# A change to a kernel

A Trainium2 kernel in raw Bass. Each change is traced through the code before it is run; then its result is given, and at the end why.

## The inputs

From the reference program:

~~~python
D_MODEL = 1024
BATCH = 1
SEQ = 256
DEPTH = 2
HEAD_DIM = 64
BLOCK = 128
A_Q_HEADS = 8
A_KV_HEADS = 2
A_GROUP = A_Q_HEADS // A_KV_HEADS
A_WINDOW = 128
B_HEADS = 8
C_HEADS = 16
C_PATTERNS = ((128, 1), (512, 4), (2048, 16))
MEM_LEN = 256
X_HEADS = 4
X_HEAD_DIM = D_MODEL // X_HEADS
D_FF = 2816
RMS_EPS = 1e-6
A_Q_W = A_Q_HEADS * HEAD_DIM
A_KV_W = A_KV_HEADS * HEAD_DIM
B_W = B_HEADS * HEAD_DIM
EVEN_IN = A_Q_W + 2 * A_KV_W + 3 * B_W
EVEN_MIX = A_Q_W + B_W
ODD_IN = 3 * C_HEADS * HEAD_DIM
ODD_MIX = C_HEADS * HEAD_DIM
EPS = 1e-6
A_HEADS = 8
A_DHEAD = 64
A_QK = A_HEADS * 2 * A_DHEAD
A_V = A_HEADS * 2 * A_DHEAD
Q_BLOCK = 128
M_HEADS = 8
M_DQK = 64
M_DV = 128
M_QK = M_HEADS * M_DQK
M_V = M_HEADS * M_DV
CONV_K = 4
CHUNK = 64
F_BIAS_OFFSET = 3.0
FFN_SCALE = 0.5
SPLIT_SIZES = [A_QK, A_QK, A_V, M_QK, M_QK, M_V, M_V, M_HEADS, M_HEADS, 2 * D_MODEL]
SPLIT_IDX = [int(v) for v in np.cumsum(SPLIT_SIZES)[:-1]]
C_IN = int(sum(SPLIT_SIZES))
def setup_inputs(seed=0):
    out = dict(first_inputs(seed))
    for name, value in second_inputs(seed + 1).items():
        if name != "x":
            out[name + "_2"] = value
    return out
def setup_inputs(seed=0):
    import zlib
    import numpy as np
    out = dict(_drawn_inputs(seed))
    spreads = {}
    factors = {'ffn1_norm': 2.839,
     'ev_q_gain': 8.0,
     'ev_k_gain': 8.0,
     'od_q_gain': 8.0,
     'od_k_gain': 8.0,
     'xa_norm': 8.0,
     'xa_mem_norm': 7.409,
     'xa_q_gain': 8.0,
     'xa_k_gain': 8.0,
     'ffn2_norm': 3.619,
     'attn_lam_q1_2': 34.71,
     'conv_b_2': 32.739,
     'igate_b_2': 200.0,
     'gate_b_2': 64.0,
     'ffn2_norm_post_2': 19.989,
     'ev_sinks': 8.0,
     'ffn1_norm_pre_2': 8.0,
     'ffn1_norm_post_2': 8.0,
     'mix_norm_pre_2': 5.994,
     'attn_lam_q2_2': 7.668,
     'attn_lam_k2_2': 8.0,
     'attn_norm_w_2': 8.0,
     'fgate_b_2': 4.374,
     'mlstm_norm_w_2': 8.0,
     'mix_norm_post_2': 8.0,
     'ffn2_norm_pre_2': 5.098}
    for name, (base, spread) in spreads.items():
        noise = np.random.default_rng([zlib.crc32(name.encode()), seed]).standard_normal(out[name].shape)
        drawn = base * np.exp(spread * noise) if base else spread * noise
        out[name] = __import__('jax').numpy.asarray(drawn.astype(out[name].dtype))
    for name, factor in factors.items():
        out[name] = (out[name] * factor).astype(out[name].dtype)
    return out
~~~

## The kernel

This version passes the check below. Parts that the changes do not touch are left out, as marked.

~~~python
import math
from contextlib import ExitStack
import numpy as np
import concourse.bass as bass
from concourse import mybir
F32 = mybir.dt.float32
F32R = mybir.dt.float32r
ALU = mybir.AluOpType
ACT = mybir.ActivationFunctionType
AX = mybir.AxisListType
P = 128
D = 1024
T = 256
C = D // P
DFF = 2816
FJ = DFF // P
HD = 64
# ... lines 18 to 20 left out
RAW = 4
RING = 6
AHEAD = 4
FFN_TILES = 3 * FJ
# ... lines 25 to 27 left out
TILES = {"ffn": FFN_TILES, "even": 13 + 6 + 8, "odd": 16 + 8 + 8, "xa": 8 + 8 + 8 + 8, "mix": 49 + 16 + 24}
# ... lines 29 to 45 left out
VEC, NVEC = vec_columns()
# ... lines 47 to 53 left out
CON, NCON = const_columns()
# ... lines 55 to 76 left out
    both = [np.ascontiguousarray(np.concatenate(b, 1).astype(np.float32)) for b in (biasa, biasc)]
# ... lines 78 to 88 left out
    def next(self, sem, k=1):
        self.count[sem] = self.count.get(sem, 0) + k
        return self.count[sem]
    def so_far(self, sem):
        return self.count.get(sem, 0)
def build(nc, stream_d, x_d, mem_d, vec_d, con_d, biasa_d, biasc_d, heads_d, out_d, stages=STAGES):
    total = sum(TILES[s] for s, _ in stages)
    with ExitStack() as ctx:
        def sb(name, shape, dt=F32):
            return ctx.enter_context(nc.sbuf_tensor(name, shape, dt))
        def sem(name):
            return ctx.enter_context(nc.semaphore(name))
# ... lines 101 to 115 left out
        sq = score[:, :, :, :].rearrange("p a b (c t) -> p (a b c) t", t=T)
        pt = sb("pt", [P, 2, 2 * T])
        rt = sb("rt", [P, 2, T])
# ... lines 119 to 122 left out
        hmid = sb("hmid", [P, 2, T])
        sb("gap_w", [P, 12])
        w_hi = sb("w_hi", [P, RING, D], F32R)
        w_lo = sb("w_lo", [P, RING, D], F32R)
# ... lines 127 to 145 left out
        bank = [ctx.enter_context(nc.psum_tensor(f"bank{i}", [P, 512], F32)) for i in range(8)]
        W_BANKS = (5, 7)
        STAT = 6
# ... lines 149 to 153 left out
        ones = con[:, CON["ones"]:CON["ones"] + P]
# ... lines 155 to 163 left out
        def acc(c):
            return bank[c // 2][:, (c % 2) * T:(c % 2 + 1) * T]
        raw_loaded = [sem(f"raw_loaded{i}") for i in range(RAW)]
        hi_split, lo_split, tile_mm, acc_done = sem("hi_split"), sem("lo_split"), sem("tile_mm"), sem("acc_done")
        gate_read, up_read, first_scaled = sem("gate_read"), sem("up_read"), sem("first_scaled")
        silu_done, hmul_done, hhi_done, hlo_done = sem("silu_done"), sem("hmul_done"), sem("hhi_done"), sem("hlo_done")
        x_ready, sq_made, sq_first, sq_second = sem("x_ready"), sem("sq_made"), sem("sq_first"), sem("sq_second")
        ss_ready, root_ready, rstd_ready = sem("ss_ready"), sem("root_ready"), sem("rstd_ready")
        norm_hi, norm_lo, mem_hi, mem_lo = sem("norm_hi"), sem("norm_lo"), sem("mem_hi"), sem("mem_lo")
# ... lines 173 to 176 left out
        s_mm, max_done, exp_done, recip_done = sem("s_mm"), sem("max_done"), sem("exp_done"), sem("recip_done")
        p_ready, a_part, a_ready = sem("p_ready"), sem("a_part"), sem("a_ready")
        tr_done, pt_ready = sem("tr_done"), sem("pt_ready")
        o_done, o_hi, o_lo, o_out = sem("o_done"), sem("o_hi"), sem("o_lo"), sem("o_out")
        zb_mm, bounded, tb_ready, sp_ready = sem("zb_mm"), sem("bounded"), sem("tb_ready"), sem("sp_ready")
        af_mm, ex_ready = sem("af_mm"), sem("ex_ready")
        g_x, g_sp, g_rows, gcol_mm, gcol_ready = (sem("g_x"), sem("g_sp"), sem("g_rows"), sem("gcol_mm"),
                                                  sem("gcol_ready"))
        conv_ready, silu_qk = sem("conv_ready"), sem("silu_qk")
        mb_mm, st_mm, d_ready, wt_ready, eb_ready = (sem("mb_mm"), sem("st_mm"), sem("d_ready"), sem("wt_ready"),
                                                     sem("eb_ready"))
        pm_ready, nd_mm, hm_ready = sem("pm_ready"), sem("nd_mm"), sem("hm_ready")
# ... lines 189 to 194 stand in the diff
        mem_loaded, bias_loaded = sem("mem_loaded"), sem("bias_loaded")
        act_step, dve_step, pool_step, out_done = sem("act_step"), sem("dve_step"), sem("pool_step"), sem("out_done")
        def groups_of(kind):
            if kind == "even":
                return [dict(maps=[([t], [4], slice(HD * m, HD * m + HD), t + 4 * m) for m in range(2)],
                             outs=[(m, HD * m, HD, HD * m, 0) for m in range(2)], dst=[t]) for t in range(4)]
            if kind == "odd":
                return [dict(maps=[([t], [8 + t], slice(HD * m, HD * m + HD), 2 * t + m) for m in range(2)],
                             outs=[(m, P * t + HD * m, HD, HD * m, 0) for m in range(2)], dst=[t]) for t in range(8)]
            if kind == "xa":
                return [dict(maps=[([8 + 2 * h, 9 + 2 * h], [2 * h, 2 * h + 1], slice(0, P), None)],
                             outs=[(0, T * h + P * m, P, 0, T * m) for m in range(2)], dst=[2 * h, 2 * h + 1])
                        for h in range(4)]
            return [dict(maps=[([h], [8 + h], slice(HD * m, HD * m + HD), None) for m in range(2)],
                         outs=[(0, P * h, P, 0, 0)], dst=[h]) for h in range(8)]
        T_BANK, O_BANK = 4, 6
        TAIL_BANK = 1
        COL_BANK = 3
        bias_tile = {"even": 13, "odd": 16}
        def bias_of(kind, i):
            if kind == "mix":
                return causal
            first = bias_tile[kind]
# ... lines 218 to 238 left out
        def spread_banks(name, i):
            if (name, i) == ("lstm", 3):
                return (STAT, 0)
# ... lines 242 to 247 stand in the diff
            def hn(name, i, a, b):
                return ("hn", name, i, layer, a, b)
            def w(k, *where):
                return ("w", "a", "x", k, *where)
            def start(*tiles):
                return ("trio", "a", "x", tiles, (T_BANK, 0, 2) if kind == "xa" else None)
# ... lines 254 to 260 stand in the diff
                        ("mem",), vh(1, 0), hb("evq", (0, 0, 1), (1, 2, 3)), vh(1, 1), hb("evk", (0, 4, 4)), ("stat", "m"),
                        vh(2, 0), ("col", "m"), ("att",), vh(2, 1)]
            if kind == "odd":
# ... lines 264 to 283 left out
                    + [w(k) for k in range(4, 12)] + [("att",)] + [w(k) for k in range(12, 16)] + [("v", "a", "x", v, i) for i in range(4)])
        def between(kind, layer):
# ... lines 286 to 298 stand in the diff
        def lstm_between(h, layer):
            def diff(kind, i):
# ... lines 301 to 326 left out
        def _(sp):
# ... lines 328 to 335 left out
            rounds = (total - RAW) // RAW
# ... lines 337 to 348 left out
        def _(pe):
# ... lines 350 to 354 left out
            evac_of = {}
            v_of = {}
# ... lines 357 to 362 stand in the diff
            rescaled = [False]
            def mm(out, lhsT, rhs, start, stop, shared=False):
                return nc.tensor.matmul(out, lhsT, rhs, start=start, stop=stop, skip_group_check=shared)
            def wait_split(n):
                pe.wait_ge(hi_split, n + 1)
                pe.wait_ge(lo_split, n + 1)
            def w_tile(n, slot, out, hi, lo, ready=None):
                wait_split(n)
                for c in range(C):
                    if ready:
                        ready(c)
                    wh, wl = w_hi[:, slot, c * P:(c + 1) * P], w_lo[:, slot, c * P:(c + 1) * P]
# ... lines 375 to 377 left out
                return last.then_inc(tile_mm, 1)
            def w_bank(read_by, count):
                k = turn[0] % 2
                turn[0] += 1
                if last_read[k]:
# ... lines 383 to 388 stand in the diff
                hi, lo = act_of[buf]
                ready = fresh.pop(buf)
                for i in range(3):
                    wait_split(n + i)
                    evac_of[tiles[i]] = t.next(w_evac)
# ... lines 394 to 400 stand in the diff
                        wh, wl = w_hi[:, slot, c * P:(c + 1) * P], w_lo[:, slot, c * P:(c + 1) * P]
                        mm(outs[i][:, 0:T], wh, hi[:, c, :], c == 0, False)
                        mm(outs[i][:, 0:T], wh, lo[:, c, :], False, False)
                        last = mm(outs[i][:, 0:T], wl, hi[:, c, :], False, c == C - 1)
                        if c == C - 1:
                            last.then_inc(tile_mm, 1)
                at[0] += 3
            def w_next(buf, read_by, where=None):
                if where is None:
                    out = w_bank(read_by, 1)
                else:
                    out = bank[where]
# ... lines 413 to 419 stand in the diff
                hi, lo = act_of[buf]
                assert buf not in fresh
                wait_split(at[0])
# ... lines 423 to 431 stand in the diff
                last.then_inc(tile_mm, 1)
                at[0] += 1
            def sum_squares(stat=STAT):
                if t.next(root_ready) > 1:
                    pe.wait_ge(root_ready, t.so_far(root_ready) - 1)
                if rescaled[0]:
                    pe.wait_ge(sq_second, t.next(sq_second))
                    mm(bank[stat][:, 0:T], ones, sq[:, 0, :], True, True).then_inc(ss_ready, 1)
# ... lines 440 to 446 left out
                pe.wait_ge(sq_second, t.next(sq_second))
                mm(bank[stat][:, 0:T], ones, sq[:, C // 2, :], False, True).then_inc(ss_ready, 1)
                t.next(rstd_ready)
                t.next(sq_made, C)
# ... lines 451 to 475 stand in the diff
            def sums_at_half(stat=STAT):
                return (lambda c: sum_squares(stat) if c == C // 2 else None) if rescaled[0] else None
            def once(s, value):
                return lambda c: pe.wait_ge(s, value) if c == 0 else None
            def ffn(k, after_mixer):
                base = k * FJ
                n0 = at[0]
                ready = each(norm_lo)
                def first_three():
# ... lines 485 to 491 stand in the diff
                            wh, wl = w_hi[:, slot, c * P:(c + 1) * P], w_lo[:, slot, c * P:(c + 1) * P]
                            mm(outs[i], wh, hi[:, c, :], c == 0, False, True)
                            mm(outs[i], wh, lo[:, c, :], False, False, True)
                            last = mm(outs[i], wl, hi[:, c, :], False, c == C - 1, True)
                            if c == C - 1:
                                last.then_inc(tile_mm, 1)
                def gate_up(n, slot, j, J):
# ... lines 499 to 505 stand in the diff
                        out = acc(c)
# ... lines 507 to 515 stand in the diff
                first_three()
                if not rescaled[0]:
# ... lines 518 to 520 left out
                pe.wait_ge(root_ready, t.so_far(root_ready))
                down(n0 + 6, s0, 0, base, first=True)
                gate_up(n0 + 7, (s0 + 1) % RING, 3, base + 3)
                down(n0 + 9, (s0 + 3) % RING, 1, base + 1)
                with pe.Fori(0, (FJ - 4) // 2) as i:
                    for u in range(2):
# ... lines 527 to 540 stand in the diff
                    w_next(u[0], w_evac, *u[3:])
                    evac_of[u[2]] = t.so_far(w_evac)
# ... lines 543 to 550 left out
                elif kind == "v":
                    for half in range(2):
# ... lines 553 to 559 stand in the diff
                    sum_squares()
                elif kind == "col":
# ... lines 562 to 572 left out
            def head_sums(name, i, layer, a, b):
# ... lines 574 to 584 left out
                else:
                    tiles = range(1 if a == b else 2)
                    outs = [bank[STAT][64 * pair + 32 * e:64 * pair + 32 * e + 32, 0:T] for e in tiles]
# ... lines 588 to 599 left out
            def head_spread(name, layer, group):
# ... lines 601 to 604 left out
                outs = [bank[k] for k in spread_banks(name, group[-1][0]) if k is not None]
# ... lines 606 to 713 left out
                        outputs(tile, 5 if kind == "odd" else 0, 6 if kind == "odd" else 4)
# ... lines 715 to 809 left out
            def tail_part(tile, hi, lo, c0, c1):
# ... lines 811 to 816 left out
                for c in range(c0, c1):
                    wh, wl = w_hi[:, slot, c * P:(c + 1) * P], w_lo[:, slot, c * P:(c + 1) * P]
# ... lines 819 to 823 left out
            def mixer(kind, layer):
# ... lines 825 to 862 left out
                tail("a", pairs(t.next(sp_lo, 4) - 4), mrg_ready)
                merged = t.next(sp_lo, C) - C
# ... lines 865 to 875 stand in the diff
                mm(bank[T_BANK][:, 0:T], w_hi[:, 0, 0:P], w_hi[:, 0, 0:T], True, True)
            previous = "ffn"
            for stage, index in stages:
# ... lines 879 to 885 left out
        def _(act):
            t = Tally()
            high_of, low_of = {"a": a_hi, "b": b_hi}, {"a": a_lo, "b": b_lo}
            at = [0]
            rescaled = [False]
# ... lines 891 to 899 left out
            def chain(ins):
                ins.then_inc(act_step, 1)
                act.wait_ge(act_step, t.next(act_step))
# ... lines 903 to 927 left out
            def square(c, source):
                nc.scalar.activation(sq[:, c, :], source, ACT.Square).then_inc(sq_made, 1)
            def token_scale(factor, e, following):
                scale = rt[:, 0, 0:T]
                root(scale, factor, e)
                if following:
                    act.wait_ge(root_ready, t.so_far(root_ready))
# ... lines 935 to 938 left out
            def x_high(name, c):
                act.wait_ge(x_ready, t.next(x_ready))
                if name:
                    high(high_of["a"], x[:, c, :], name, c, norm_hi)
                    square(c, x[:, c, :])
            def ffn(k, following, after_mixer):
                base, n0 = k * FJ, at[0]
# ... lines 946 to 963 stand in the diff
                split_to(n0 + 6)
                silu(0, first_scaled, 3 * k + 1)
                split_to(n0 + 7)
                h_high(0, base)
                split_to(n0 + 8)
# ... lines 969 to 977 stand in the diff
                            m = first + 3 * u + e
                            split(i * 12 + m, m % RAW, m % RING, i * (16 * (12 // RAW)) + 16 * (m // RAW + 1))
                        step(u % 2, i * 12 + (n0 + 4 + 3 * u), i * 4 + (base + 2 + u), splits)
# ... lines 981 to 1000 stand in the diff
            def unit(kind, *u):
# ... lines 1002 to 1013 left out
                elif kind in ("v", "vh"):
                    _, norm, dst, i = u[:4]
# ... lines 1016 to 1019 left out
                        return
# ... lines 1021 to 1028 stand in the diff
                elif kind == "mh":
                    for c in (u[0], u[0] + 1):
                        high(high_of["b"], mem[:, c, :], f"mem{u[1]}", c, mem_hi)
# ... lines 1032 to 1283 left out
        def _(dve):
# ... lines 1285 to 1293 left out
            def chain(ins):
                ins.then_inc(dve_step, 1)
                dve.wait_ge(dve_step, t.next(dve_step))
            def minus(out, a, hi):
                return nc.vector.tensor_tensor(out, a, hi.bitcast(F32), ALU.subtract)
# ... lines 1299 to 1319 left out
            def add_squares():
                base = t.so_far(sq_made)
                t.next(sq_made, C)
                for c in range(C // 2 + 1, C):
                    dve.wait_ge(sq_made, base + c + 1)
                    ins = nc.vector.tensor_tensor(sq[:, C // 2, :], sq[:, C // 2, :], sq[:, c, :], ALU.add)
                    if c < C - 1:
                        chain(ins)
                ins.then_inc(sq_second, 1)
# ... lines 1329 to 1333 left out
            def fold_squares():
                dve.wait_ge(sq_made, t.next(sq_made, C))
                for n in (4, 2, 1):
                    chain(nc.vector.tensor_tensor(sq[:, 0:n, :], sq[:, 0:n, :], sq[:, n:2 * n, :], ALU.add))
                dve.wait_ge(floor_made, t.next(floor_made))
# ... lines 1339 to 1348 stand in the diff
                chain(nc.vector.reciprocal(rstd["m"][:, :], rt[:, 0, 0:T]))
            def restore_x():
                for c in range(C):
                    ins = nc.vector.tensor_tensor(x[:, c, :], x[:, c, :], rstd["m"][:, :], ALU.mult)
                    if c < C - 1:
                        ins.then_inc(dve_step, 1)
# ... lines 1355 to 1359 left out
            def last_norm(source, name):
                r = rt[:, 0, 0:T]
                factors(r)
                temp = z[:, 16:24, :]
                def add(c):
                    dve.wait_ge(dve_step, base + c + 1)
                    nc.vector.tensor_tensor(x[:, c, :], temp[:, c, :], x[:, c, :], ALU.add).then_inc(x_ready, 1)
# ... lines 1367 to 1369 left out
                for c in range(C + 1):
                    if c < C:
                        nc.vector.scalar_tensor_tensor(temp[:, c, :], source(c), gain(name, c), r, ALU.mult, ALU.mult)\
                            .then_inc(dve_step, 1)
                    if c:
                        add(c - 1)
            def post_norm(source, name, following):
# ... lines 1377 to 1396 stand in the diff
            def ffn(k, following, after_mixer):
                base, n0 = k * FJ, at[0]
                r = rstd["x"][:, :]
                def gate_scale(j, n):
                    dve.wait_ge(tile_mm, n + 1)
                    nc.vector.tensor_tensor(sil[:, j % 2, :], gate_up_of(j, after_mixer)[0], r, ALU.mult)\
                        .then_inc(gate_read, 1)
                def up_scale(j, n):
                    dve.wait_ge(tile_mm, n + 1)
                    nc.vector.tensor_tensor(hmid[:, j % 2, :], gate_up_of(j, after_mixer)[1], r, ALU.mult)\
                        .then_inc(up_read, 1)
                def raw_copy(out, source, n, signal):
                    dve.wait_ge(tile_mm, n + 1)
                    nc.vector.tensor_copy(out, source).then_inc(signal, 1)
                def rescale(part, signal, count):
                    dve.wait_ge(signal, count)
                    nc.vector.tensor_tensor(part, part, r, ALU.mult).then_inc(first_scaled, 1)
                def product(jj, J, ready=up_read, count=None):
                    dve.wait_ge(ready, count or J + 1)
# ... lines 1416 to 1425 stand in the diff
                    if splits:
                        splits(1)
                    up_scale(2 + u, n + 1)
# ... lines 1429 to 1435 stand in the diff
                raw_copy(sil[:, 1, :], gate_up_of(1, after_mixer)[0], n0 + 2, gate_read)
                if rescaled[0]:
# ... lines 1438 to 1446 left out
                split_to(n0 + 7)
                product(1, base + 1)
# ... lines 1449 to 1457 stand in the diff
                        restore_x()
                    with dve.Fori(0, more) as i:
                        for u in range(4):
                            def splits(e, u=u):
                                m = first + 12 * done_rounds + 3 * u + e
                                split(i * 12 + m, m % RAW, m % RING)
                            step(u % 2, i * 12 + (n0 + 4 + 12 * done_rounds + 3 * u),
                                 i * 4 + (base + 2 + 4 * done_rounds + u), splits)
# ... lines 1466 to 1472 stand in the diff
                    part_of_squares()
                    if following:
                        post_norm(acc, f"post{k}", following)
                    else:
# ... lines 1477 to 1490 stand in the diff
                    norm, tile = u[1:3]
                    out = bank[u[3] if len(u) > 3 else W_BANKS[turn[0] % 2]]
                    dve.wait_ge(tile_mm, at[0] + 1)
                    if tile in stick_queries:
                        nc.vector.scalar_tensor_tensor(z[:, tile, :], out[:, 0:T], HD ** -0.5, rstd[norm][:, :],
                                                       ALU.mult, ALU.mult).then_inc(w_evac, 1)
                    else:
                        nc.vector.tensor_tensor(z[:, tile, :], out[:, 0:T], rstd[norm][:, :], ALU.mult).then_inc(w_evac, 1)
# ... lines 1499 to 1501 left out
                elif kind == "trio":
                    _, norm, tiles, where = u
                    n, k = at[0], turn[0] % 2
                    outs = [bank[i] for i in where or (W_BANKS[k], W_BANKS[1 - k], T_BANK)]
# ... lines 1506 to 1693 left out
                    chain(nc.vector.tensor_tensor_scan(xf, con[0:8, CON['ones']:CON['ones'] + T], e, 0.0, ALU.mult, ALU.add))
# ... lines 1695 to 1763 left out
            def mixer(kind, layer, following):
# ... lines 1765 to 1806 left out
                first = t.next(mrg_ready, 2 * C) - 2 * C
                def part(k):
                    dve.wait_ge(sp_hi, t.next(sp_hi))
                    minus(low_of["b"][:, k, :], z[:, 16 + k, :], high_of["b"][:, k, :]).then_inc(sp_lo, 1)
                for k in range(C):
                    next_tile()
                    dve.wait_ge(tile_mm, at[0])
# ... lines 1814 to 1817 left out
                    dve.wait_ge(mrg_ready, first + C)
                    nc.vector.tensor_tensor(z[:, 16 + k, :], z[:, 16 + k, :], z[:, 40 + k, :], ALU.add)\
                        .then_inc(mrg_ready, 1)
# ... lines 1821 to 1831 stand in the diff
            for k, value in enumerate((EPS, HD * EPS, T * EPS, EPS / diff_scale(0) ** 2, EPS / diff_scale(1) ** 2,
                                       4 * EPS, 1e-30)):
                nc.vector.memset(eps[:, k:k + 1], value).then_inc(dve_step, 1)
            nc.vector.memset(one[:, :], 1.0).then_inc(dve_step, 1)
# ... lines 1836 to 1854 left out
        def _(pool):
            t = Tally()
            high_of, low_of = {"a": a_hi, "b": b_hi}, {"a": a_lo, "b": b_lo}
            pool.dma_start(vec[:, 0:C], vec_d[:, 0:C]).then_inc(gain_loaded, 16)
            evac_of = {}
            def chain(ins):
                ins.then_inc(pool_step, 1)
                pool.wait_ge(pool_step, t.next(pool_step))
            def add_squares():
                base = t.so_far(sq_made)
                t.next(sq_made, C)
                for c in range(1, C // 2):
                    pool.wait_ge(sq_made, base + c + 1)
                    ins = nc.gpsimd.tensor_tensor(sq[:, 0, :], sq[:, 0, :], sq[:, c, :], ALU.add)
# ... lines 1869 to 1891 left out
            def conv(layer, c):
# ... lines 1893 to 1896 left out
                for back in range(4):
                    if back == 0:
                        ins = nc.gpsimd.tensor_scalar(out, src, tap(3), gain(f"convb{layer}", c), ALU.mult, ALU.add)
                    else:
                        chain(nc.gpsimd.tensor_scalar(term[:, back:T], src[:, 0:T - back], tap(3 - back), 1.0,
                                                      ALU.mult, ALU.mult))
                        ins = nc.gpsimd.tensor_tensor(out[:, back:T], out[:, back:T], term[:, back:T], ALU.add)
# ... lines 1904 to 1930 left out
            def bias_tiles(kind):
                first = bias_tile[kind]
# ... lines 1933 to 1946 left out
            for (stage, index), following in zip(stages, gains_after(stages)):
                if stage == "ffn" and index == 0:
                    spread(n0, 2, mem, mem_d, C // 2, mem_loaded)
                    spread(n0 + 16, 3, bias_tiles("even"), biasa_d.rearrange("p (a t) -> p a t", t=T), 4, bias_loaded)
# ... lines 1951 to 1953 left out
                    spread(n0, 6, bias_tiles("odd"), biasc_d.rearrange("p (a t) -> p a t", t=T), 4, bias_loaded)
# ... lines 1955 to 1962 left out
                if stage == "mix":
# ... lines 1964 to 1966 left out
                    for k in range(C):
# ... lines 1968 to 1975 stand in the diff
    import numpy as _np
# ... lines 1977 to 2013 left out
    for stage, i in STAGES:
# ... lines 2015 to 2081 left out
~~~

## The check

Each version is built for the chip and then run in the instruction-level simulator with its race detector on. The run must end, and the outputs must be finite and agree with the reference within bounds. A version can fail by a data race, a semaphore race, a deadlock, NaN or inf, wrong values, a read of memory that it has not written, or a refusal by the build. The simulator fills memory that was never written with NaN and refuses most reads of bytes that still belong to an earlier tile.

## Change 1, to the kernel above

~~~diff
--- before.py
+++ after.py
@@ -189,6 +189,7 @@
         mo_ready, ym_ready, lam_sum, lam_exp = sem("mo_ready"), sem("ym_ready"), sem("lam_sum"), sem("lam_exp")
         sp_hi, sp_lo, gate_ready, mrg_ready = sem("sp_hi"), sem("sp_lo"), sem("gate_ready"), sem("mrg_ready")
         y_ready, floor_made = sem("y_ready"), sem("floor_made")
+        x_scaled = sem("x_scaled")
         gain_loaded, par_loaded, con_loaded = sem("gain_loaded"), sem("par_loaded"), sem("con_loaded")
         heads_loaded = sem("heads_loaded")
         x_loaded = [sem(f"x_loaded{half}") for half in range(2)]
@@ -242,6 +243,8 @@
             if name in ("diff", "lstm") or (name, i) == ("odk", 3):
                 return (STAT, None)
             return (0, 1, 2, 3) if name in ("odq", "odk") and i == 1 else (2, 3)
+        def value_width(kind, i):
+            return P if kind == "even" and i == 2 else T
         def before(kind, layer):
             def hs(name, i, a, b):
                 return ("hs", name, i, layer, a, b)
@@ -254,7 +257,7 @@
             def hb(name, *pairs):
                 return ("hb", name, layer, pairs)
             def vh(i, half):
-                return ("vh", "a" if kind == "odd" or kind == "even" else "b", "x" if kind in ("odd", "even") else "m", v, i, half)
+                return ("vh", "a" if kind == "odd" or kind == "even" else "b", "x" if kind in ("odd", "even") else "m", v, i, half, value_width(kind, i))
             if kind == "even":
                 return [start(0, 1, 2), w(3, 0), hs("evq", 0, 0, 1), w(4, 1), ("col", "x"), hn("evq", 0, 0, 1),
                         hs("evq", 1, 2, 3), vh(0, 0), hn("evq", 1, 2, 3), hs("evk", 0, 4, 4), vh(0, 1), hn("evk", 0, 4, 4),
@@ -286,13 +289,13 @@
             if kind == "even":
                 return [[("w", "a", "x", 5 + 2 * g), ("w", "a", "x", 6 + 2 * g)] for g in range(4)]
             if kind == "odd":
-                out = [[("vh", "a", "x", v, (g + 1) // 2, (g + 1) % 2)] for g in range(7)] + [[]]
+                out = [[("vh", "a", "x", v, (g + 1) // 2, (g + 1) % 2, T)] for g in range(7)] + [[]]
                 out[0].append(("hn", "odk", 3, layer, 14, 15))
                 out[1].insert(0, ("hb", "odk", layer, ((2, 12, 13), (3, 14, 15))))
                 return out
             if kind == "xa":
                 k3 = ("xak", 3, layer, 6, 7)
-                return [[("vh", "b", "m", v, 0, 1), ("hn", *k3)]] + [[("v", "b", "m", v, g)] for g in range(1, 4)]
+                return [[("vh", "b", "m", v, 0, 1, T), ("hn", *k3)]] + [[("v", "b", "m", v, g)] for g in range(1, 4)]
             rest = [("w", "a", "x", 16 + k) for k in range(8)] + [("v", "a", "x", v2, i) for i in range(4)]
             rest += [("w", "a", "x", 24 + k) for k in range(8)]
             return [rest[2 * g:2 * g + 2] for g in range(4)] + [rest[8 + 3 * g:11 + 3 * g] for g in range(4)]
@@ -357,6 +360,7 @@
             v_out = [None]
             tail_out = {}
             stat_read = [0]
+            first_high = [0]
             att = [None]
             act_of = {"a": (a_hi, a_lo), "b": (b_hi, b_lo)}
             fresh = {}
@@ -383,6 +387,15 @@
                     pe.wait_ge(*last_read[k])
                 last_read[k] = (read_by, t.next(read_by, count))
                 return bank[W_BANKS[k]]
+            def first_chunk(outs, n, hi, lo, ready, shared):
+                pe.wait_ge(norm_hi, first_high[0])
+                parts = [(outs[i], w_hi[:, (n + i) % RING, 0:P], w_lo[:, (n + i) % RING, 0:P]) for i in range(3)]
+                for out, wh, wl in parts:
+                    mm(out[:, 0:T], wh, hi[:, 0, :], True, False, shared)
+                    mm(out[:, 0:T], wl, hi[:, 0, :], False, False, shared)
+                ready(0)
+                for out, wh, wl in parts:
+                    mm(out[:, 0:T], wh, lo[:, 0, :], False, False, shared)
             def three(buf, tiles, where):
                 k, n = turn[0] % 2, at[0]
                 outs = [bank[i] for i in where or (W_BANKS[k], W_BANKS[1 - k], T_BANK)]
@@ -394,7 +407,9 @@
                 if where is None:
                     turn[0] += 2
                     last_read[k], last_read[1 - k] = (w_evac, evac_of[tiles[0]]), (w_evac, evac_of[tiles[1]])
-                for c in range(C):
+                if rescaled[0]:
+                    first_chunk(outs, n, hi, lo, ready, False)
+                for c in range(1 if rescaled[0] else 0, C):
                     ready(c)
                     for i in range(3):
                         slot = (n + i) % RING
@@ -413,7 +428,7 @@
                     t.next(read_by)
                 w_tile(at[0], at[0] % RING, out[:, 0:T], *act_of[buf], fresh.pop(buf, None))
                 at[0] += 1
-            def v_half(buf, half):
+            def v_half(buf, half, width=T):
                 if half == 0:
                     v_out[0] = w_bank(v_ready, 2)
                 out = v_out[0]
@@ -423,9 +438,9 @@
                 slot = at[0] % RING
                 for e in range(4):
                     c = 4 * half + e
-                    wh, wl = w_hi[:, slot, e * T:(e + 1) * T], w_lo[:, slot, e * T:(e + 1) * T]
+                    wh, wl = w_hi[:, slot, e * T:e * T + width], w_lo[:, slot, e * T:e * T + width]
                     for b in range(2):
-                        o, tok = out[:, b * T:(b + 1) * T], slice(b * P, b * P + P)
+                        o, tok = out[:, b * T:b * T + width], slice(b * P, b * P + P)
                         mm(o, hi[:, c, tok], wh, c == 0 and b == 0, False, True)
                         mm(o, lo[:, c, tok], wh, False, False, True)
                         last = mm(o, hi[:, c, tok], wl, False, c == C - 1, True)
@@ -451,25 +466,19 @@
             def keep_going(n):
                 for _ in range(n):
                     mm(bank[T_BANK][:, 0:T], ones, con[:, 0:T], True, True)
-            def sum_of_parts():
+            def sum_of_all():
                 base = t.so_far(sq_made)
                 t.next(sq_made, C)
                 pe.wait_ge(root_ready, t.next(root_ready) - 1)
-                for c in (C - 2, C - 1):
-                    pe.wait_ge(sq_made, base + c + 1)
-                    mm(bank[STAT][:, 0:T], ones, sq[:, c, :], c == C - 2, False)
                 pe.wait_ge(sq_second, t.next(sq_second))
-                mm(bank[STAT][:, 0:T], ones, sq[:, 0, :], False, True).then_inc(ss_ready, 1)
-            def sum_chunk(c):
-                if c == 0:
-                    pe.wait_ge(root_ready, t.next(root_ready) - 1)
-                pe.wait_ge(sq_made, t.next(sq_made))
-                last = mm(bank[STAT][:, 0:T], ones, sq[:, c, :], c == 0, c == C - 1)
-                if c == C - 1:
-                    last.then_inc(ss_ready, 1)
+                mm(bank[STAT][:, 0:T], ones, sq[:, 0, :], True, False)
+                pe.wait_ge(sq_made, base + C)
+                mm(bank[STAT][:, 0:T], ones, sq[:, C - 1, :], False, True).then_inc(ss_ready, 1)
             def each(s):
                 base = t.so_far(s)
                 t.next(s, C)
+                if s is norm_lo:
+                    first_high[0] = t.next(norm_hi, C) - C + 1
                 return lambda c: pe.wait_ge(s, base + c + 1)
             def pairs(base):
                 return lambda c: pe.wait_ge(sp_lo, base + c // 2 + 1) if c % 2 == 0 else None
@@ -485,7 +494,9 @@
                     outs = [*gate_up_of(0, after_mixer), gate_up_of(1, after_mixer)[0]]
                     for i in range(3):
                         wait_split(n0 + i)
-                    for c in range(C):
+                    if rescaled[0]:
+                        first_chunk(outs, n0, hi, lo, ready, True)
+                    for c in range(1 if rescaled[0] else 0, C):
                         ready(c)
                         for i in range(3):
                             slot = (n0 + i) % RING
@@ -499,7 +510,22 @@
                     for part, freed in ((0, gate_read), (1, up_read)):
                         pe.wait_ge(freed, J - 1)
                         w_tile(n + part, (slot + part) % RING, gate_up_of(j, False)[part], hi, lo)
-                def down(n, slot, jj, J, first=False, final=False):
+                def last_two(n, J):
+                    wait_split(n)
+                    wait_split(n + 1)
+                    pe.wait_ge(hlo_done, J)
+                    for c in range(C):
+                        for e in range(2):
+                            slot, jj = (n + e) % RING, 2 * e
+                            wh, wl = w_hi[:, slot, c * P:(c + 1) * P], w_lo[:, slot, c * P:(c + 1) * P]
+                            mm(acc(c), wh, h[0][:, jj, :], False, False, True)
+                            mm(acc(c), wh, h[1][:, jj, :], False, False, True)
+                            last = mm(acc(c), wl, h[0][:, jj, :], False, e == 1, True)
+                            if c == C - 1:
+                                last.then_inc(tile_mm, 1)
+                        if c < C - 1:
+                            last.then_inc(acc_done, 1)
+                def down(n, slot, jj, J, first=False):
                     wait_split(n)
                     pe.wait_ge(hlo_done, J + 1)
                     for c in range(C):
@@ -507,9 +533,7 @@
                         wh, wl = w_hi[:, slot, c * P:(c + 1) * P], w_lo[:, slot, c * P:(c + 1) * P]
                         mm(out, wh, h[0][:, jj, :], first and c % 2 == 0, False, True)
                         mm(out, wh, h[1][:, jj, :], False, False, True)
-                        last = mm(out, wl, h[0][:, jj, :], False, final, True)
-                        if final and c % 2 and c < C - 1:
-                            last.then_inc(acc_done, 1)
+                        last = mm(out, wl, h[0][:, jj, :], False, False, True)
                     last.then_inc(tile_mm, 1)
                 (hi, lo), h = act_of["a"], act_of["b"]
                 s0 = n0 % RING
@@ -527,14 +551,11 @@
                         n, slot, J = i * 6 + (n0 + 10 + 3 * u), (s0 + 10 + 3 * u) % RING, i * 2 + (base + 4 + u)
                         gate_up(n, slot, 4 + u, J)
                         down(n + 2, (slot + 2) % RING, u, J - 2)
-                for j in (FJ - 2, FJ - 1):
-                    n = n0 + FFN_TILES - FJ + j
-                    down(n, n % RING, j % 2, base + j, final=j == FJ - 1)
+                last_two(n0 + FFN_TILES - 2, base + FJ)
                 at[0] += FFN_TILES
                 if k >= 4:
-                    keep_going(1)
-                    sum_of_parts()
-                    keep_going(7 if k < 7 else 0)
+                    sum_of_all()
+                    keep_going(4 if k < 7 else 0)
                 t.next(x_ready, C)
             def unit(kind, *u):
                 if kind == "w":
@@ -553,7 +574,7 @@
                         v_half(u[0], half)
                     v_of[u[3]] = t.so_far(v_ready)
                 elif kind == "vh":
-                    v_half(u[0], u[4])
+                    v_half(u[0], u[4], u[5])
                     v_of[u[3]] = t.so_far(v_ready)
                 elif kind == "stat":
                     pe.wait_ge(hroot, t.so_far(hroot))
@@ -865,11 +886,8 @@
                 fresh["b"] = lambda c: pe.wait_ge(sp_lo, merged + c + 1)
                 for k in range(C):
                     w_next("b", y_ready)
-                    if k:
-                        sum_chunk(k - 1)
-                keep_going(1)
-                sum_chunk(C - 1)
-                keep_going(6)
+                sum_of_all()
+                keep_going(4)
                 t.next(x_ready, C)
             pe.wait_ge(hi_split, 1)
             for _ in range(20):
@@ -946,18 +964,19 @@
                 def silu(jj, ready, count):
                     act.wait_ge(ready, count)
                     nc.scalar.activation(sil[:, jj, :], sil[:, jj, :], ACT.Silu).then_inc(silu_done, 1)
-                def h_high(jj, J):
+                def h_high(jj, J, to=None):
                     act.wait_ge(hmul_done, J + 1)
-                    nc.scalar.copy(high_of["b"][:, jj, :], hmid[:, jj, :]).then_inc(hhi_done, 1)
-                def step(u, n, J, splits):
+                    nc.scalar.copy(high_of["b"][:, to or jj, :], hmid[:, jj, :]).then_inc(hhi_done, 1)
+                def step(u, n, J, splits, last=False):
                     if splits:
                         splits(0)
                         splits(1)
                     silu(u, gate_read, J + 1)
                     if splits:
                         splits(2)
-                    act.wait_ge(tile_mm, n + 3)
-                    h_high(u, J)
+                    if not last:
+                        act.wait_ge(tile_mm, n + 3)
+                    h_high(u, J, 2 if last else None)
                 split_to(n0 + 6 if rescaled[0] else n0 + 5)
                 pre_root(rstd["x"][:, :], FFN_STAT)
                 warm(ACT.Silu)
@@ -969,9 +988,7 @@
                 silu(1, first_scaled, 3 * k + 3)
                 h_high(1, base + 1)
                 first = n0 + 4 + AHEAD
-                rounds = (FJ - 2) // 4
-                if n0 + FFN_TILES == total:
-                    rounds -= 1
+                rounds = (FJ - 2) // 4 - 1
                 with act.Fori(0, rounds) as i:
                     for u in range(4):
                         def splits(e, u=u):
@@ -981,20 +998,19 @@
                 done[0] = first + 12 * rounds
                 for j in range(2 + 4 * rounds, FJ):
                     split_to(n0 + 3 * j + 1 + AHEAD)
-                    step(j % 2, n0 + 3 * j - 2, base + j, None)
+                    step(j % 2, n0 + 3 * j - 2, base + j, None, j == FJ - 1)
                 at[0] += FFN_TILES
                 split_to(at[0] + AHEAD)
-                t.next(acc_done, 3)
+                t.next(acc_done, C - 1)
                 if following or k >= 4:
                     warm(ACT.Sqrt)
                 if k >= 4:
-                    for g in range(C // 2):
-                        if g < 3:
-                            act.wait_ge(acc_done, t.so_far(acc_done) - 2 + g)
+                    for c in range(C):
+                        if c < C - 1:
+                            act.wait_ge(acc_done, t.so_far(acc_done) - (C - 2) + c)
                         else:
                             act.wait_ge(tile_mm, at[0])
-                        for c in (2 * g, 2 * g + 1):
-                            square(c, acc(c))
+                        square(c, acc(c))
                     token_scale(4.0 / D, 5, following)
                 for c in range(C):
                     x_high(following, c)
@@ -1021,8 +1037,9 @@
                     act.wait_ge(tile_mm, at[0])
                     act.wait_ge(rcol_ready, t.so_far(rcol_ready))
                     out = bank[W_BANKS[turn[0] % 2]]
+                    width = u[5] if kind == "vh" else T
                     for b in range(2):
-                        nc.scalar.activation(dst[:, b, T * i:T * i + T], out[:, b * T:(b + 1) * T], ACT.Copy,
+                        nc.scalar.activation(dst[:, b, T * i:T * i + width], out[:, b * T:b * T + width], ACT.Copy,
                                              scale=rcol[norm][:, b:b + 1]).then_inc(v_ready, 1)
                     t.next(v_ready, 2)
                     turn[0] += 1
@@ -1339,10 +1356,10 @@
                 nc.vector.tensor_tensor(sq[:, 0, :], sq[:, 0, :], rt[:, 1, 0:T], ALU.add).then_inc(sq_second, 1)
             def part_of_squares():
                 base = t.so_far(sq_made)
-                for c in range(1, C - 2):
+                for c in range(1, C - 1):
                     dve.wait_ge(sq_made, base + c + 1)
                     ins = nc.vector.tensor_tensor(sq[:, 0, :], sq[:, 0, :], sq[:, c, :], ALU.add)
-                    if c < C - 3:
+                    if c < C - 2:
                         chain(ins)
                 ins.then_inc(sq_second, 1)
             def inverse_scale():
@@ -1377,20 +1394,14 @@
                 t.next(sq_made, C)
                 dve.wait_ge(root_ready, t.next(root_ready))
                 temp = z[:, 16:24, :]
-                base = t.so_far(dve_step)
-                t.next(dve_step, C)
-                def scaled(c):
-                    if c < C:
-                        nc.vector.tensor_tensor(temp[:, c, :], x[:, c, :], rt[:, 0, 0:T], ALU.mult).then_inc(dve_step, 1)
                 def add(c):
-                    dve.wait_ge(dve_step, base + c + 1)
+                    if c:
+                        dve.wait_ge(x_scaled, t.next(x_scaled))
                     nc.vector.scalar_tensor_tensor(x[:, c, :], source(c), gain(name, c), temp[:, c, :], ALU.mult, ALU.add)\
                         .then_inc(x_ready, 1)
-                scaled(0)
+                chain(nc.vector.tensor_tensor(temp[:, 0, :], x[:, 0, :], rt[:, 0, 0:T], ALU.mult))
                 add(0)
-                scaled(1)
                 for c in range(C):
-                    scaled(c + 2)
                     if c + 1 < C:
                         add(c + 1)
                     x_low(following, c, fold_squares)
@@ -1416,10 +1427,10 @@
                     dve.wait_ge(silu_done, J + 1)
                     nc.vector.tensor_tensor(hmid[:, jj, :], sil[:, jj, :], hmid[:, jj, :], ALU.mult)\
                         .then_inc(hmul_done, 1)
-                def h_low(jj, J):
+                def h_low(jj, J, to=None):
                     dve.wait_ge(hhi_done, J + 1)
-                    minus(low_of["b"][:, jj, :], hmid[:, jj, :], high_of["b"][:, jj, :]).then_inc(hlo_done, 1)
-                def step(u, n, J, splits):
+                    minus(low_of["b"][:, to or jj, :], hmid[:, jj, :], high_of["b"][:, to or jj, :]).then_inc(hlo_done, 1)
+                def step(u, n, J, splits, last=False):
                     if splits:
                         splits(0)
                     gate_scale(2 + u, n)
@@ -1429,7 +1440,7 @@
                     product(u, J)
                     if splits:
                         splits(2)
-                    h_low(u, J)
+                    h_low(u, J, 2 if last else None)
                 split_to(n0 + 5)
                 raw_copy(sil[:, 0, :], gate_up_of(0, after_mixer)[0], n0, gate_read)
                 raw_copy(hmid[:, 0, :], gate_up_of(0, after_mixer)[1], n0 + 1, up_read)
@@ -1449,9 +1460,7 @@
                 split_to(n0 + 8)
                 h_low(1, base + 1)
                 first = n0 + 4 + AHEAD
-                rounds = (FJ - 2) // 4
-                if n0 + FFN_TILES == total:
-                    rounds -= 1
+                rounds = (FJ - 2) // 4 - 1
                 for done_rounds, more in ((0, 2), (2, rounds - 2)):
                     if done_rounds and rescaled[0]:
                         inverse_scale()
@@ -1466,7 +1475,7 @@
                 done[0] = first + 12 * rounds
                 for j in range(2 + 4 * rounds, FJ):
                     split_to(n0 + 3 * j + 1 + AHEAD)
-                    step(j % 2, n0 + 3 * j - 2, base + j, None)
+                    step(j % 2, n0 + 3 * j - 2, base + j, None, j == FJ - 1)
                 at[0] += FFN_TILES
                 split_to(at[0] + AHEAD)
                 if k >= 4:
@@ -1477,14 +1486,14 @@
                         last_norm(acc, f"post{k}")
                 else:
                     for c in range(C):
-                        if c < 6:
-                            dve.wait_ge(acc_done, t.so_far(acc_done) + c // 2 + 1)
+                        if c < C - 1:
+                            dve.wait_ge(acc_done, t.so_far(acc_done) + c + 1)
                         else:
                             dve.wait_ge(tile_mm, at[0])
                         residual(c, acc(c), 0.5)
                         x_low(following, c - 1)
                     x_low(following, C - 1)
-                t.next(acc_done, 3)
+                t.next(acc_done, C - 1)
                 t.next(x_ready, C)
             def unit(kind, *u):
                 if kind == "w":
@@ -1821,11 +1830,19 @@
                     if k:
                         part(k - 1)
                 part(C - 1)
+                squares = t.so_far(sq_made)
+                def square_added(c):
+                    dve.wait_ge(sq_made, squares + c + 1)
+                    return nc.vector.tensor_tensor(sq[:, 0, :], sq[:, 0, :], sq[:, c, :], ALU.add)
                 for k in range(C):
+                    if k == C - 1:
+                        square_added(C - 2).then_inc(sq_second, 1)
                     next_tile()
                     turn[0] += 1
                     if k == 1:
                         restore_x()
+                    if 2 <= k < C - 1:
+                        chain(square_added(k - 1))
                 dve.wait_ge(y_ready, t.next(y_ready, C))
                 post_norm(lambda c: z[:, 8 + c, :], f"mixpost{layer}", following)
                 t.next(x_ready, C)
@@ -1968,8 +1985,12 @@
                         for u in projection_between(k, index):
                             unit(*u)
                 t.next(x_ready, C)
+                t.next(root_ready, 2 if stage == "even" else 1)
                 if has_post(stage, index):
                     t.next(sq_made, 2 * C if following else C)
+                    pool.wait_ge(root_ready, t.next(root_ready))
+                    for c in range(1, C if following else 0):
+                        nc.gpsimd.tensor_tensor(z[:, 16 + c, :], x[:, c, :], rt[:, 0, 0:T], ALU.mult).then_inc(x_scaled, 1)
                 elif following:
                     add_squares()
 def kernel(**inputs):
~~~

### Trace

1. Hunks in order.
 - `x_scaled`: new semaphore.
 - `value_width`, and a sixth field in the "vh" tuples: value tile 2 of "even" shrinks to 128 columns.
 - `first_high`, `first_chunk`: PE starts chunk 0 on `norm_hi`, in `three` and `first_three`.
 - `v_half(width)`: narrower PSUM and weight slices.
 - `sum_of_all` replaces `sum_of_parts` and `sum_chunk`: `sq`, `sq_second`, STAT bank 6.
 - `last_two` replaces the last two `down` calls: banks 0-3, `acc_done` now 7 per ffn instead of 3.
 - ACT and DVE `step(last)`: hidden slot 2 of the b buffers; `rounds` becomes 4.
 - ACT `square(c, acc(c))` and DVE `residual` wait per chunk.
 - `part_of_squares` and the mixer's `square_added`: DVE sums squares 0..6.
 - `post_norm` and Pool: Pool makes `z[:, 17:24, :]` from `x` and `rt`.

2. `value_width`. The even values span A_KV_W + B_W = 128 + 512 = 640 columns, that is 2.5 tiles of 256, so tile 2 has 128 real columns. PE writes `out[:, b * T:b * T + width]` and ACT reads the same range. `u[5]` exists in every printed "vh" tuple. The DVE handler of "vh" is left out. The printed value offsets need nothing past 640, so this closes on the shape constants.

3. `first_chunk`. Is chunk 0's high part written before it is read? `pe.wait_ge(norm_hi, first_high[0])` uses `t.next(norm_hi, C) - C + 1`, which is 1, 9, 17 and so on for successive norms, and ACT's `x_high` passes `norm_hi` once per chunk. The low part is read only after `ready(0)`. Both callers run `wait_split` for all three tiles first. The three outputs must lie in separate banks, because the old loop also gave each its own start in turn at c == 0 and a shared bank would have lost its written-bits. Each output's first matmul has start True, and the loop from chunk 1 has `c == 0` False. The sum is complete.

4. Slot 2. For j = 20, n = n0+58 and ACT still waits `tile_mm` n0+61, which covers tile 60, the down of j = 18 in slot 0. For j = 21 that wait is gone, and the old reader of slot 1 is tile 63 (j = 19). The writes go to `to or jj` = 2, which that matmul does not read. `last_two` reads `jj = 2 * e`, so 0 and 2, after `hlo_done >= base + 22`, which covers both. The WAR suspicion closes on `2 if last else None`.

5. Splits. Four rounds cover j = 2..17 and end at `done = n0 + 56`. The tail calls `split_to` at n0+59, 62, 65 and 68. Tile 67 reuses the slot of tile 61, the gate of j = 21, whose PE wait needs only j ≤ 19 read. Tiles 64 and 65 are therefore split before `last_two` needs them. No cycle shows.

6. Square sums. `part_of_squares` adds c = 1..6 into chunk 0; PE adds `sq[:, 0]` and `sq[:, 7]`, so all eight are counted. In the mixer k = 2..6 adds chunks 1..5 with a chain, and k = 7 adds chunk 6 with `sq_second`. A trip waits for the square of tile k-1, which is split earlier. STAT is bank 6; PE reaches it after `hlo_done`, by which time DVE has read the gate and up values of j = 21. This closes.

7. Pool's scaling. Is `root_ready` counted correctly? Pool advances 1 per stage, 2 for "even" (x and mem), then one more for a post norm; the unseen mem code fits the `("stat", "m")` unit in "even". Pool emits 7 `x_scaled` increments when `following`, and DVE consumes 7 at c = 1..7. `x[:, c, :]` is overwritten only after that wait. `z[:, 16, :]` comes from DVE with a chain. The previous readers of `z[:, 16:24]` precede `sq_second`, which leads through `ss_ready` to `root_ready`. Pool's operands are SBUF tensors, so they are legal for it. This closes.

8. `acc_done` counts. PE increments for c = 0..6. ACT, after `t.next(acc_done, C - 1)`, waits so_far - 6 + c, which is base + c + 1. DVE waits so_far + c + 1. Chunk 7 uses `tile_mm` at n0+66. The counts agree and the values are final: `last` is the e = 1 matmul.

9. Which banks are live at that moment? `acc(c)` is `bank[c // 2][:, (c % 2) * T:(c % 2 + 1) * T]`. After c = 0, PE increments `acc_done` and goes straight on to c = 1: six matmuls into bank 0, columns 256..511, all 128 partitions. The released reader, DVE's `residual(0, acc(0), 0.5)` for k < 4 or ACT's `square(0, acc(0))` for k ≥ 4, reads bank 0, columns 0..255, in the same quadrants.

10. Does anything hold PE back or delay the reader? In `last_two` there is no wait inside the c loop; the splits and `hlo_done` are waited once at the top. The reader's only wait is the first `acc_done`. The old code signalled only on `c % 2`, after both halves of a bank, and the readers used `c // 2` or pairs `(2 * g, 2 * g + 1)`. That separation is removed.

11. Middle trip: after c = 2 the reader takes bank 1's first half while PE writes acc(3) in bank 1. Likewise c = 4 with acc(5) in bank 2, and c = 6 with acc(7) in bank 3; only the last chunk waits for the final matmul. After an odd c the next chunk is in another bank, unless the reader lags. The Trainium skill's page "PSUM — Partial Sum Buffer" says that a TensorE write and a VectorE or ScalarE read of one bank × quadrant collide even at disjoint columns, and asks for guarding by bank, not by address. So the byte ranges are ordered but the bank accesses are not.

12. Weighing. The copies, counts and new Pool reads close. The one fault met is the per-chunk release in `last_two`, first in the first ffn, where DVE reads bank 0 beside PE's writes for chunk 1. No printed line orders them. The remaining doubt is whether the detector judges by bank or only by overlapping bytes; by bytes alone the version would run to correct values. The forecast is a PSUM bank conflict.

Verdict before the run: it fails with a data race (chance of passing: 42 in 100).

### Result

The version failed with a data race.

~~~text
PsumBankConflict: PSUM bank conflict (core 0): DVE READ(bank0) and the earlier PE WRITE(bank0) both use PSUM bank 0, partitions 0-31, and nothing orders them: the earlier instruction is PE instruction #1570 and engine DVE is only synchronized with PE instructions through #1564.
Prior Instruction I-632 :  PE Matmult out=[dt.float32@bank0_set+256:[[512, 128], [1, 256]]] in=[dt.float32r@b_set+1024:[[4096, 128], [1, 256]], dt.float32r@w_lo_set+5248:[[6144, 128], [1, 128]]] start_tensor_calc=False stop_tensor_calc=True tile_size=(128, 128) tile_position=(0, 0)  update:S[acc_done]++1
Current Instruction I-18303 : DVE TensorScalarPtr wait:S[acc_done]>=1 out=[dt.float32@x_set:[[2048, 128], [1, 256]]] in=[dt.float32@bank0_set:[[512, 128], [1, 256]], 0.5, dt.float32@x_set:[[2048, 128], [1, 256]]] op0=AluOpType.mult reverse0=False op1=AluOpType.add reverse1=False apply_transpose=False is_tensor_scalar_addr=False is_scalar_tensor_tensor=True is_tensor_tensor_scan=False negate_second_output=False  update:S[x_ready]++1
~~~

## Trying a fix

Steps 9 to 11 found it: after `acc_done` >= 1, DVE's `residual(0, acc(0), 0.5)` reads bank0 while PE #1570, I-632, writes `bank0_set+256`, which is acc(1). DVE is synchronized only through #1564. ACT's `square` has the same slip. Readers must wait for the bank's odd chunk.

~~~diff
--- before.py
+++ after.py
@@ -1007,6 +1007,6 @@
                 if k >= 4:
                     for c in range(C):
-                        if c < C - 1:
-                            act.wait_ge(acc_done, t.so_far(acc_done) - (C - 2) + c)
+                        if c < C - 2:
+                            act.wait_ge(acc_done, t.so_far(acc_done) - (C - 2) + (c | 1))
                         else:
                             act.wait_ge(tile_mm, at[0])
@@ -1487,6 +1487,6 @@
                 else:
                     for c in range(C):
-                        if c < C - 1:
-                            dve.wait_ge(acc_done, t.so_far(acc_done) + c + 1)
+                        if c < C - 2:
+                            dve.wait_ge(acc_done, t.so_far(acc_done) + (c | 1) + 1)
                         else:
                             dve.wait_ge(tile_mm, at[0])
~~~

Chunks 0 to 5 now wait for base + 2, 4 or 6, after both halves of their bank; chunks 6 and 7 wait for `tile_mm`. PE still gives seven increments, all in its own order, so the tallies of C - 1 agree and no wait forms a cycle. The main risk is a second fault in Pool's scaling, the mixer's square sums or a left-out handler, hidden because the first ffn stopped the run. Chance of passing: 80 in 100.

The patched version passed the check.

The run confirms that waiting for both halves of a bank, on DVE and ACT together, clears the conflict; neither hunk was tested alone, and the patched version was not run on a chip. The patch cures the fault. It gives up the change's release per chunk: even chunks are again read only after their odd partner, and the increments after chunks 0, 2, 4 and 6 release no reader by themselves. No other printed place needs mending.

## Why change 1 failed

The rule that decides the case comes from the Trainium skill's page "PSUM — Partial Sum Buffer", and the check enforces it: a TensorE write and a VectorE read of one bank and quadrant must be ordered, even at disjoint columns. Before the change, `c % 2` in `down` gave that order. By that page, where the two accesses overlap in time, a chip raises PSUM_COLLISION and the reader gets mostly wrong data (not run).

The trace in hindsight. The forecast was right, and steps 9 to 11 decided it. One clause of step 11 is false, though nothing rests on it: after an odd c the next chunk is in another bank whether or not the reader lags, because `acc(c)` fixes the bank by `c // 2`. The result settles the doubt of step 12: the checker judges two engines' PSUM accesses by bank and quadrant, not by overlapping bytes. The failing run stopped before the later banks and the ACT `square` path. Step 5 rests on the left-out `split_to`; step 6 on where the gate and up values of j = 21 lie; step 7 on Pool's count for "even", whose mem code is left out; step 2 on the left-out DVE handler of "vh". The patched version leaves all those parts as they were and passes.

To carry over. When a change makes a matmul's completion signal finer, check that every TensorE write to that PSUM bank in the quadrants read is still ordered with the reader, either finished before the read or held until after it. Disjoint columns of one bank and quadrant still conflict between any two of TensorE, VectorE and ScalarE.
